# Moving the low-rank rate products and their sigmoids from the end of one half-step to the start of the next in the RWKV chunk stage, with the early tensor-engine and vector-engine work reordered around them

A Trainium2 kernel in raw Bass, reviewed for correctness before it was run.

## The reference

~~~python
import numpy as np
import jax
import jax.numpy as jnp
from jax import lax
D_MODEL = 1024
BATCH = 1
SEQ = 2048
DEPTH = 1
GRID_W = 64
CTX_LEN = 256
RET_HEAD_DIM = 128
RET_WIDTH = D_MODEL // 2
RET_HEADS = RET_WIDTH // RET_HEAD_DIM
RET_CHUNK = 128
RET_EPS = 1e-5
ROPE_BASE = 10000.0
RWKV_HEAD_DIM = 64
RWKV_WIDTH = D_MODEL // 2
RWKV_HEADS = RWKV_WIDTH // RWKV_HEAD_DIM
DECAY_LORA = 64
ICLR_LORA = 64
GATE_LORA = 128
RWKV_EPS = 64e-5
N_EXPERTS = 16
EXPERT_FF = 1024
CAPACITY_FACTOR = 2
N_MOD = 6
NORM_EPS = 1e-6
STATE_SIZES = (RET_WIDTH, RET_WIDTH, RWKV_WIDTH, RWKV_WIDTH, DECAY_LORA, ICLR_LORA)
QUERY_SIZES = (RET_WIDTH, RET_WIDTH, RWKV_WIDTH, GATE_LORA, 2 * D_MODEL)
STATE_COLS = sum(STATE_SIZES)
IN_COLS = STATE_COLS + sum(QUERY_SIZES)
SHIFT_STATE_COLS = 2 * RWKV_WIDTH + DECAY_LORA + ICLR_LORA
SHIFT_QUERY_COLS = RWKV_WIDTH + GATE_LORA
SHIFT_COLS = SHIFT_STATE_COLS + SHIFT_QUERY_COLS
kernel_name = 'hybrid_retention_rwkv7_ecmoe_dit_layer'
def _split(z, sizes):
    offs = np.cumsum((0,) + tuple(sizes))
    return [z[..., int(offs[i]):int(offs[i + 1])] for i in range(len(sizes))]
def _ident(a):
    return a
def _flip(a):
    return a[:, ::-1]
def _heads(a, dim):
    return a.reshape(a.shape[:-1] + (a.shape[-1] // dim, dim))
def _rmsnorm(x, g):
    xf = x.astype(jnp.float32)
    y = xf * lax.rsqrt(jnp.mean(xf * xf, axis=-1, keepdims=True) + NORM_EPS)
    return (y * g.astype(jnp.float32)).astype(x.dtype)
def _head_norm(x, eps):
    xf = x.astype(jnp.float32)
    mu = jnp.mean(xf, axis=-1, keepdims=True)
    var = jnp.mean(jnp.square(xf - mu), axis=-1, keepdims=True)
    y = (xf - mu) * lax.rsqrt(var + eps)
    return y.reshape(y.shape[:-2] + (-1,))
def _rope_2d(x):
    n = x.shape[1]
    t = jnp.arange(n)
    half = x.shape[-1] // 2
    nfreq = half // 2
    inv = ROPE_BASE ** (-jnp.arange(nfreq, dtype=jnp.float32) / nfreq)
    ang = jnp.concatenate([(t // GRID_W).astype(jnp.float32)[:, None] * inv,
                           (t % GRID_W).astype(jnp.float32)[:, None] * inv], axis=-1)
    cos = jnp.cos(ang)[None, :, None, :].astype(x.dtype)
    sin = jnp.sin(ang)[None, :, None, :].astype(x.dtype)
    x1, x2 = x[..., :half], x[..., half:]
    return jnp.concatenate([x1 * cos - x2 * sin, x1 * sin + x2 * cos], axis=-1)
def _centred_shift(p, mu):
    prev = jnp.pad(p[:, :-1], ((0, 0), (1, 0), (0, 0)))
    nxt = jnp.pad(p[:, 1:], ((0, 0), (0, 1), (0, 0)))
    return p + mu[0] * (prev - p) + mu[1] * (nxt - p)
def _retention_chunkwise(q, k, v, log_gamma, r0):
    b, t, h, _ = q.shape
    dv = v.shape[-1]
    n_chunks = t // RET_CHUNK
    lg = log_gamma.astype(jnp.float32)
    pos = jnp.arange(RET_CHUNK, dtype=jnp.float32)
    diff = pos[:, None] - pos[None, :]
    intra = jnp.where(diff >= 0, jnp.exp(lg[:, None, None] * jnp.maximum(diff, 0.0)), 0.0)
    cross = jnp.exp(lg[None, :] * (pos[:, None] + 1.0))
    tail = jnp.exp(lg[None, :] * (RET_CHUNK - 1.0 - pos[:, None]))
    chunk_decay = jnp.exp(lg * RET_CHUNK)
    def to_chunks(a):
        a = a.astype(jnp.float32).reshape(b, n_chunks, RET_CHUNK, h, a.shape[-1])
        return jnp.moveaxis(a, 1, 0)
    def step(r, xs):
        qc, kc, vc = xs
        s = jnp.einsum('bihd,bjhd->bhij', qc, kc) * intra
        o = (jnp.einsum('bhij,bjhe->bihe', s, vc)
             + jnp.einsum('bihd,bhde->bihe', qc, r) * cross[None, :, :, None])
        r = r * chunk_decay[None, :, None, None] + jnp.einsum('bjhd,bjhe->bhde', kc * tail[None, :, :, None], vc)
        return r, o
    r_final, o = lax.scan(step, r0.astype(jnp.float32), (to_chunks(q), to_chunks(k), to_chunks(v)))
    o = jnp.moveaxis(o, 0, 1).reshape(b, t, h, dv)
    return o.astype(v.dtype), r_final
def _retention_final_state(k, v, log_gamma):
    t = k.shape[1]
    w = jnp.exp(log_gamma[None, :] * (t - 1.0 - jnp.arange(t, dtype=jnp.float32)[:, None]))
    return jnp.einsum('bjhd,bjhe->bhde', k.astype(jnp.float32) * w[None, :, :, None], v.astype(jnp.float32))
def _rwkv7_scan(s0, w, k, v, kk, a, r=None):
    seq = [w, k, v, kk, a] + ([] if r is None else [r])
    xs = tuple(jnp.moveaxis(t.astype(jnp.float32), 1, 0) for t in seq)
    def step(s, xt):
        wt, kt, vt, kkt, at = xt[:5]
        sa = jnp.einsum('bhvk,bhk->bhv', s, -kkt)
        s = (s * wt[:, :, None, :] + sa[..., None] * (kkt * at)[:, :, None, :]
             + vt[..., None] * kt[:, :, None, :])
        if r is None:
            return s, None
        return s, jnp.einsum('bhvk,bhk->bhv', s, xt[5])
    s, ys = lax.scan(step, s0, xs)
    if r is None:
        return s, None
    return s, jnp.moveaxis(ys, 0, 1).astype(v.dtype)
def _side_state(h, lp, latent):
    z = h @ lp['w_in'][:, :STATE_COLS]
    ret_k, ret_v = _split(z[..., :2 * RET_WIDTH], (RET_WIDTH, RET_WIDTH))
    zr = _centred_shift(z[..., 2 * RET_WIDTH:], lp['rwkv_mu'][:, :SHIFT_STATE_COLS])
    k, v, wd, ad = _split(zr, (RWKV_WIDTH, RWKV_WIDTH, DECAY_LORA, ICLR_LORA))
    ret_k = _heads(ret_k, RET_HEAD_DIM) * (RET_HEAD_DIM ** -0.5)
    if latent:
        ret_k = _rope_2d(ret_k)
    kk = _heads(k * lp['rwkv_k_k'], RWKV_HEAD_DIM).astype(jnp.float32)
    kk = kk * lax.rsqrt(jnp.sum(kk * kk, axis=-1, keepdims=True) + 1e-12)
    u = lp['rwkv_w0'][:, None, None, :] + jnp.einsum('btr,drc->dbtc', jnp.tanh(wd), lp['rwkv_w2'])
    w = jnp.exp(-jnp.exp(-jax.nn.softplus(-u.astype(jnp.float32)) - 0.5))
    a = jax.nn.sigmoid(lp['rwkv_a0'][:, None, None, :] + jnp.einsum('btr,drc->dbtc', ad, lp['rwkv_a2']))
    k_dir = k[None] * (1.0 + (a - 1.0) * lp['rwkv_k_a'])
    return {'ret_k': ret_k, 'ret_v': _heads(ret_v, RET_HEAD_DIM), 'kk': kk,
            'w': _heads(w, RWKV_HEAD_DIM), 'a': _heads(a, RWKV_HEAD_DIM),
            'k': _heads(k_dir, RWKV_HEAD_DIM), 'v': _heads(v, RWKV_HEAD_DIM)}
def _side_query(h, lp, latent):
    z = h @ lp['w_in'][:, STATE_COLS:]
    ret_q, ret_g = _split(z[..., :2 * RET_WIDTH], (RET_WIDTH, RET_WIDTH))
    zr = _centred_shift(z[..., 2 * RET_WIDTH:2 * RET_WIDTH + SHIFT_QUERY_COLS], lp['rwkv_mu'][:, SHIFT_STATE_COLS:])
    r, gd = _split(zr, (RWKV_WIDTH, GATE_LORA))
    merge = z[..., 2 * RET_WIDTH + SHIFT_QUERY_COLS:]
    ret_q = _heads(ret_q, RET_HEAD_DIM)
    if latent:
        ret_q = _rope_2d(ret_q)
    return {'ret_q': ret_q, 'ret_g': ret_g, 'r': _heads(r, RWKV_HEAD_DIM),
            'rwkv_g': jax.nn.sigmoid(gd) @ lp['rwkv_g2'], 'merge': jax.nn.sigmoid(merge)}
def _branch_merge(ret_o, rwkv_o, st, qu, lp):
    dt = qu['ret_g'].dtype
    y_ret = (jax.nn.silu(qu['ret_g']) * (_head_norm(ret_o, RET_EPS) * lp['ret_gn_g']).astype(dt)) @ lp['w_br_ret']
    r_k = lp['rwkv_r_k'].reshape(RWKV_HEADS, RWKV_HEAD_DIM)
    bonus = jnp.sum(qu['r'][None] * st['k'] * r_k, axis=-1, keepdims=True).sum(0) * st['v']
    y_rw = (_head_norm(rwkv_o, RWKV_EPS) * lp['rwkv_ln_g'] + lp['rwkv_ln_b']).astype(dt)
    y_rw = ((y_rw + bonus.reshape(bonus.shape[:-2] + (-1,))) * qu['rwkv_g']) @ lp['w_br_rwkv']
    g_ret, g_rw = jnp.split(qu['merge'], 2, axis=-1)
    return (g_ret * y_ret + g_rw * y_rw) @ lp['w_out']
def _token_mixer(h_lat, h_ctx, lp, ctx_out):
    st_l = _side_state(h_lat, lp, True)
    qu_l = _side_query(h_lat, lp, True)
    st_c = _side_state(h_ctx, lp, False)
    qu_c = _side_query(h_ctx, lp, False) if ctx_out else None
    log_gamma = -jnp.exp(lp['ret_log_decay'].astype(jnp.float32))
    b = h_lat.shape[0]
    zero_ret = jnp.zeros((b, RET_HEADS, RET_HEAD_DIM, RET_HEAD_DIM), jnp.float32)
    zero_rw = jnp.zeros((b, RWKV_HEADS, RWKV_HEAD_DIM, RWKV_HEAD_DIM), jnp.float32)
    ret_l, rw_l, ret_c, rw_c = [], [], [], []
    for d, f in enumerate((_ident, _flip)):
        if ctx_out:
            o, r_state = _retention_chunkwise(f(qu_c['ret_q']), f(st_c['ret_k']), f(st_c['ret_v']), log_gamma[d], zero_ret)
            ret_c.append(f(o))
        else:
            r_state = _retention_final_state(f(st_c['ret_k']), f(st_c['ret_v']), log_gamma[d])
        o, _ = _retention_chunkwise(f(qu_l['ret_q']), f(st_l['ret_k']), f(st_l['ret_v']), log_gamma[d], r_state)
        ret_l.append(f(o))
        s_state, o = _rwkv7_scan(zero_rw, f(st_c['w'][d]), f(st_c['k'][d]), f(st_c['v']), f(st_c['kk']),
                                 f(st_c['a'][d]), f(qu_c['r']) if ctx_out else None)
        if ctx_out:
            rw_c.append(f(o))
        _, o = _rwkv7_scan(s_state, f(st_l['w'][d]), f(st_l['k'][d]), f(st_l['v']), f(st_l['kk']),
                           f(st_l['a'][d]), f(qu_l['r']))
        rw_l.append(f(o))
    y_lat = _branch_merge(ret_l[0] + ret_l[1], rw_l[0] + rw_l[1], st_l, qu_l, lp)
    y_ctx = _branch_merge(ret_c[0] + ret_c[1], rw_c[0] + rw_c[1], st_c, qu_c, lp) if ctx_out else None
    return y_lat, y_ctx
def _expert_choice_ffn(h, w_router, w_gate, w_up, w_down):
    b, n, d = h.shape
    cap = CAPACITY_FACTOR * n // N_EXPERTS
    aff = jax.nn.softmax((h @ w_router).astype(jnp.float32), axis=-1)
    gate, idx = lax.top_k(jnp.swapaxes(aff, 1, 2), cap)
    xg = jax.vmap(lambda hb, ib: hb[ib])(h, idx)
    hid = jax.nn.silu(jnp.einsum('becd,edf->becf', xg, w_gate)) * jnp.einsum('becd,edf->becf', xg, w_up)
    out = jnp.einsum('becf,efd->becd', hid, w_down) * gate[..., None].astype(h.dtype)
    return jax.vmap(lambda ob, ib: jnp.zeros((n, d), ob.dtype).at[ib.reshape(-1)].add(ob.reshape(-1, d)))(out, idx)
def setup_inputs(seed: int = 0) -> dict:
    key = jax.random.key(seed)
    ks = iter(jax.random.split(key, 32))
    f32 = jnp.float32
    def nrm(shape, scale):
        return scale * jax.random.normal(next(ks), shape, f32)
    L, D = DEPTH, D_MODEL
    ret_init = jnp.log(-jnp.log1p(-(2.0 ** (-5.0 - jnp.arange(RET_HEADS, dtype=f32)))))
    return {
        'x': nrm((BATCH, SEQ, D), 1.0),
        'c': nrm((BATCH, D), 1.0),
        'ctx': nrm((BATCH, CTX_LEN, D), 1.0),
        'c_ctx': nrm((D,), 1.0),
        'w_mod': nrm((L, D, N_MOD * D), 0.5 * D ** -0.5),
        'b_mod': nrm((L, N_MOD * D), 0.02),
        'norm_g': 1.0 + nrm((L, 4, D), 0.05),
        'w_in': nrm((L, D, IN_COLS), D ** -0.5),
        'ret_log_decay': ret_init[None, None, :] + nrm((L, 2, RET_HEADS), 0.1),
        'ret_gn_g': 1.0 + nrm((L, RET_WIDTH), 0.05),
        'rwkv_mu': jax.random.uniform(next(ks), (L, 2, SHIFT_COLS), f32, 0.0, 0.5),
        'rwkv_k_k': 0.85 + nrm((L, RWKV_WIDTH), 0.05),
        'rwkv_k_a': 1.0 + nrm((L, RWKV_WIDTH), 0.05),
        'rwkv_r_k': nrm((L, RWKV_WIDTH), 0.1),
        'rwkv_w0': jax.random.uniform(next(ks), (L, 2, RWKV_WIDTH), f32, -6.0, 0.0),
        'rwkv_w2': nrm((L, 2, DECAY_LORA, RWKV_WIDTH), 0.5 * DECAY_LORA ** -0.5),
        'rwkv_a0': nrm((L, 2, RWKV_WIDTH), 0.1),
        'rwkv_a2': nrm((L, 2, ICLR_LORA, RWKV_WIDTH), ICLR_LORA ** -0.5),
        'rwkv_g2': nrm((L, GATE_LORA, RWKV_WIDTH), GATE_LORA ** -0.5),
        'rwkv_ln_g': 1.0 + nrm((L, RWKV_WIDTH), 0.05),
        'rwkv_ln_b': nrm((L, RWKV_WIDTH), 0.02),
        'w_br_ret': nrm((L, RET_WIDTH, D), RET_WIDTH ** -0.5),
        'w_br_rwkv': nrm((L, RWKV_WIDTH, D), RWKV_WIDTH ** -0.5),
        'w_out': nrm((L, D, D), D ** -0.5),
        'w_router': nrm((L, D, N_EXPERTS), D ** -0.5),
        'w_gate': nrm((L, N_EXPERTS, D, EXPERT_FF), D ** -0.5),
        'w_up': nrm((L, N_EXPERTS, D, EXPERT_FF), D ** -0.5),
        'w_down': nrm((L, N_EXPERTS, EXPERT_FF, D), EXPERT_FF ** -0.5),
    }
def reference(x, c, ctx, c_ctx, w_mod, b_mod, norm_g, w_in, ret_log_decay, ret_gn_g, rwkv_mu,
              rwkv_k_k, rwkv_k_a, rwkv_r_k, rwkv_w0, rwkv_w2, rwkv_a0, rwkv_a2, rwkv_g2,
              rwkv_ln_g, rwkv_ln_b, w_br_ret, w_br_rwkv, w_out, w_router, w_gate, w_up, w_down):
    for l in range(DEPTH):
        last = l == DEPTH - 1
        lp = {'w_in': w_in[l], 'ret_log_decay': ret_log_decay[l], 'ret_gn_g': ret_gn_g[l],
              'rwkv_mu': rwkv_mu[l], 'rwkv_k_k': rwkv_k_k[l], 'rwkv_k_a': rwkv_k_a[l], 'rwkv_r_k': rwkv_r_k[l],
              'rwkv_w0': rwkv_w0[l], 'rwkv_w2': rwkv_w2[l], 'rwkv_a0': rwkv_a0[l], 'rwkv_a2': rwkv_a2[l],
              'rwkv_g2': rwkv_g2[l], 'rwkv_ln_g': rwkv_ln_g[l], 'rwkv_ln_b': rwkv_ln_b[l],
              'w_br_ret': w_br_ret[l], 'w_br_rwkv': w_br_rwkv[l], 'w_out': w_out[l]}
        ng = norm_g[l]
        sh1, sc1, g1, sh2, sc2, g2 = jnp.split((jax.nn.silu(c) @ w_mod[l] + b_mod[l])[:, None, :], N_MOD, axis=-1)
        csh1, csc1, cg1, csh2, csc2, cg2 = jnp.split(jax.nn.silu(c_ctx) @ w_mod[l] + b_mod[l], N_MOD, axis=-1)
        h_lat = _rmsnorm(x, ng[0]) * (1.0 + sc1) + sh1
        h_ctx = _rmsnorm(ctx, ng[0]) * (1.0 + csc1) + csh1
        y_lat, y_ctx = _token_mixer(h_lat, h_ctx, lp, not last)
        x = x + g1 * _rmsnorm(y_lat, ng[1])
        h2 = _rmsnorm(x, ng[2]) * (1.0 + sc2) + sh2
        x = x + g2 * _rmsnorm(_expert_choice_ffn(h2, w_router[l], w_gate[l], w_up[l], w_down[l]), ng[3])
        if not last:
            ctx = ctx + cg1 * _rmsnorm(y_ctx, ng[1])
            hc2 = _rmsnorm(ctx, ng[2]) * (1.0 + csc2) + csh2
            ctx = ctx + cg2 * _rmsnorm(_expert_choice_ffn(hc2, w_router[l], w_gate[l], w_up[l], w_down[l]), ng[3])
    return x
_drawn_inputs = setup_inputs
def setup_inputs(seed=0):
    import zlib
    import numpy as np
    out = dict(_drawn_inputs(seed))
    spreads = {}
    factors = {'rwkv_ln_b': 7.867, 'rwkv_a0': 3.592, 'rwkv_w2': 2.667}
    for name, (base, spread) in spreads.items():
        noise = np.random.default_rng([zlib.crc32(name.encode()), seed]).standard_normal(out[name].shape)
        drawn = base * np.exp(spread * noise) if base else spread * noise
        out[name] = jnp.asarray(drawn.astype(out[name].dtype))
    for name, factor in factors.items():
        out[name] = (out[name] * factor).astype(out[name].dtype)
    return out
~~~

## The kernel before

This version passed the check below.

Parts that the change does not touch are left out, as marked.

~~~python
from contextlib import ExitStack
import numpy as np
import concourse.bass as bass
from concourse import mybir
F32 = mybir.dt.float32
F32R = mybir.dt.float32r
BF16 = mybir.dt.bfloat16
I32 = mybir.dt.int32
U32 = mybir.dt.uint32
ALU = mybir.AluOpType
ACT = mybir.ActivationFunctionType
AX = mybir.AxisListType
P = 128
D = 1024
KT = D // P
CTX, LAT = 256, 2048
TOK = CTX + LAT
NT = TOK // P
CT = CTX // P
RH, RD = 4, 128
WH, WD = 8, 64
HALF = 512
NE, CAP, FF = 16, 256, 1024
MOD = 6 * D
EPS = 1e-6
RET_EPS, RWKV_EPS = 1e-5, 64e-5
DEC = float(np.exp(-0.5))
ds = bass.ds
Z_RK, Z_RV, Z_K, Z_V, Z_WA, Z_GD, Z_RQ, Z_R, Z_RG, Z_MG = 0, 4, 8, 12, 16, 17, 18, 22, 26, 30
NZ = 46
START = 1
class Room:
# ... lines 33 to 43 left out
    def sb(self, name, shape, dt=F32):
        return self.stack.enter_context(self.nc.sbuf_tensor(f"{self.tag}__{name}", list(shape), dt))
    def ps(self, name, shape, dt=F32):
        return self.stack.enter_context(self.nc.psum_tensor(f"{self.tag}__{name}", list(shape), dt))
    def sem(self, name, start=None):
        self.sems.append((self.nc.alloc_semaphore(f"{self.tag}__{name}"), self.start if start is None else start))
# ... lines 50 to 70 left out
def projection(nc, T):
    EARLY = 2 * D // 256
    LATE = 4 * D // 256
# ... lines 74 to 153 left out
def rwkv_channels(nc, T):
    W = TOK + 1
    SEGS = [(0, CTX, 0), (CTX + 1, W, CTX)]
    with Room(nc, "rch", start=0) as room:
# ... lines 158 to 164 left out
        X = [sb(f"X{u}", [P, W + 2]) for u in range(3)]
        Y = [sb(f"Y{u}", [P, W]) for u in range(2)]
# ... lines 167 to 182 left out
        BL = [(512 * b, min(512, W - 512 * b)) for b in range(5)]
        zT = T["zT"].rearrange("(n p) t -> n p t", p=P)
        tiled = {n: T[n].rearrange("(n p) t -> n p t", p=P) for n in ("kS", "kkn", "kka", "vS", "rS", "rrk", "gT")}
        JOBS = [("wa", 0, Z_WA, 8), ("gd", 0, Z_GD, 13)]
# ... lines 187 to 340 left out
def rwkv_chunks(nc, T):
    C = P
    NG, GH = 2, 4
    LEV = 6
    with Room(nc, "rwc") as room:
# ... lines 346 to 362 left out
        AR = [sb(f"AR{d}", [P, 4, 2, C]) for d in range(2)]
        beta, kappa = [sb(n, [P, 4, C]) for n in ("beta", "kappa")]
        BK = [sb(f"BK{d}", [P, WH, 4, C]) for d in range(2)]
# ... lines 366 to 368 left out
        R, U = sb("R", [P, HALF]), sb("U", [P, HALF])
        H = [sb(f"H{d}", [P, 4, WD]) for d in range(2)]
# ... lines 371 to 375 left out
        XB, TP, TTP = [[room.ps(f"{n}{g}", [P, 512]) for g in range(NG)] for n in ("XB", "TP", "TTP")]
        PB = [room.ps(f"PB{u}", [P, 512]) for u in range(2)]
        MB = (XB, PB, XB, TTP)
# ... lines 379 to 381 left out
        N = dict(um=1, am=1, m1=4, trm=3, bonm=1, t0m=2, xm=12, tm=12, ttm=12, em=2, gm=6, rhm=1, y1m=1, uum=1, ym=1, sm=1,
# ... lines 383 to 386 left out
        S = {n: sem(n) for n in N}
        y_out, b_out = sem("y_out"), sem("b_out")
        block = room.block()
        NLD = 8
# ... lines 391 to 397 left out
        def _(sp):
# ... lines 399 to 414 left out
            READERS = (("am", 1), ("kd1", 1), ("kd2", 1), ("bd", 1), ("al", 1), ("rho", 1), ("bonp", 1), ("trm", 3))
# ... lines 416 to 489 left out
                for g in range(NG):
                    gp.wait_ge(S["t32"], at("t32", g + 1) + START)
                    gp.wait_ge(S["ed"], at("ed", g + 1) + START)
                    gp.tensor_tensor(ImT[:, g, :, :], ident[:, None, :].to_broadcast([P, GH, C]), T32[:, g, :, :],
                                     ALU.subtract).then_inc(S["imt"], 1)
            halves(gp, prologue, body, lambda at: None)
        @block.scalar
        def _(act):
            cp = lambda out, in_, n: act.activation(out, in_, ACT.Copy).then_inc(S[n], 1)
            act.wait_ge(const_in, 16 * 14 + START)
            act.activation(identb[:, :], ident[:, :], ACT.Copy).then_inc(const_ok, 1)
            act.activation(firstb[:, :, :], first[:, :, :], ACT.Copy).then_inc(const_ok, 1)
            act.wait_ge(const_ok, 4 + START)
            def rates(d, at, ahead):
                act.wait_ge(S["um"], at("um", 1, ahead) + START)
                act.wait_ge(S["dd2"], at("dd2", 0, ahead) + START)
                act.activation(sg[:, :, :], f4(PB[0]), ACT.Sigmoid).then_inc(S["sgu"], 1)
                act.wait_ge(S["am"], at("am", 1, ahead) + START)
                act.wait_ge(S["bd"], at("bd", 0, ahead) + START)
                act.activation(av[:, :, :], f4(PB[1]), ACT.Sigmoid).then_inc(S["asg"], 1)
            def scales(d):
                return (D, DEC, D2, -DEC) if d == 0 else (D2, -DEC, D, DEC)
            def scale_bk(d, at, ahead):
                x1, s1, x2, s2 = scales(d)
                act.wait_ge(S["dd2"], at("dd2", 1, ahead) + START)
                act.wait_ge(S["kappad"], at("kappad", 0, ahead) + START)
                act.activation(e_bk[:, :, :], x1[:, :, :], ACT.Exp, scale=s1).then_inc(S["ebk"], 1)
            def scale_al(d, at, ahead):
                x1, s1, x2, s2 = scales(d)
                act.wait_ge(S["al"], at("al", 0, ahead) + START)
                act.activation(e_al[:, :, :], x2[:, :, :], ACT.Exp, scale=s2).then_inc(S["eal"], 1)
            def scale_rho(d, at, ahead):
                x1, s1, x2, s2 = scales(d)
                act.wait_ge(S["rho"], at("rho", 0, ahead) + START)
                act.activation(e_rho[:, :, :], x1[:, :, :], ACT.Exp, scale=-s1).then_inc(S["erho"], 1)
            def carry(d, at, ahead):
                act.wait_ge(S["fld"], at("fld", 1, ahead) + START)
                act.wait_ge(S["hup"], at("hup", 0, ahead - 1) + START if ahead else START)
                act.activation(F[:, :], fl[:, :], ACT.Exp, scale=-DEC).then_inc(S["fex"], 1)
            def starts(d, at, ahead):
                def half(g):
                    act.wait_ge(S["m1d"], at("m1d", GH * g + GH, ahead) + START)
                    cp(ATb[:, g, :, :], BK[d][:, GH * g:GH * g + GH, 0, :], "atb")
                def turned(j):
                    act.wait_ge(S["trm"], at("trm", j + 1, ahead) + START)
                    cp((beta_t, kappa_t, v_t)[j][d][:, :], PB[j % 2][:, :], "trc")
                half(0)
                turned(0)
                turned(1)
                turned(2)
                half(1)
                act.wait_ge(S["bonm"], at("bonm", 1, ahead) + START)
                act.wait_ge(b_out, at("bonc", 0, ahead) * 16 + START)
                cp(bo[:, :], PB[1][:, 0:8], "bonc")
            def prologue(at):
                rates(0, at, 0)
                scale_bk(0, at, 0)
                scale_al(0, at, 0)
                scale_rho(0, at, 0)
                carry(0, at, 0)
                starts(0, at, 0)
                rates(1, at, 1)
            def copies(l, at):
                for g in range(NG):
                    if l:
                        act.wait_ge(S["tm"], at("tm", 2 * (l - 1) + g + 1) + START)
                    else:
                        act.wait_ge(S["t0m"], at("t0m", g + 1) + START)
                    cp(Tb[:, g, :, :], f4(TP[g]), "tbc")
                if l:
                    for g in range(NG):
                        act.wait_ge(S["ttm"], at("ttm", 2 * (l - 1) + g + 1) + START)
                        cp(TTb[:, g, :, :], f4(TTP[g]), "ttc")
            def right_side(at):
                act.wait_ge(S["rhm"], at("rhm", 1) + START)
                act.wait_ge(S["uum"], at("uum") + START)
                cp(R[:, :], PB[0][:, :], "rhc")
            def solved(at):
                act.wait_ge(S["uum"], at("uum", 1) + START)
                act.wait_ge(S["sm"], at("sm") + START)
                cp(U[:, :], PB[1][:, :], "uc")
            def outputs(at):
                act.wait_ge(S["ym"], at("ym", 1) + START)
                act.wait_ge(y_out, at("yc") * 16 + START)
                cp(yo[:, :, :], f4(PB[0]), "yc")
            def body(i, d, at):
                e = 1 - d
                copies(0, at)
                copies(1, at)
                right_side(at)
                copies(2, at)
                copies(3, at)
                scale_bk(e, at, 1)
                copies(4, at)
                scale_al(e, at, 1)
                scale_rho(e, at, 1)
                carry(e, at, 1)
                copies(5, at)
                solved(at)
                act.wait_ge(S["gd"], at("gd", 6) + START)
                act.wait_ge(S["imt"], at("imt") + START)
                for g in range(NG):
                    act.wait_ge(S["tm"], at("tm", 11 + g) + START)
                    cp(T32[:, g, :, :], f4(TP[g]), "t32")
                outputs(at)
                for g in range(NG):
                    act.wait_ge(S["ttm"], at("ttm", 11 + g) + START)
                    cp(TT32[:, g, :, :], f4(TTP[g]), "tt32")
                act.wait_ge(S["sm"], at("sm", 1) + START)
                starts(e, at, 1)
                rates(d, at, 2)
            def epilogue(at):
                right_side(at)
                solved(at)
                outputs(at)
            halves(act, prologue, body, epilogue)
        @block.vector
        def _(ve):
            tt = ve.tensor_tensor
            ve.wait_ge(const_ok, 4 + START)
            def running(d, at, ahead):
                ve.wait_ge(S["sgu"], at("sgu", 1, ahead) + START)
                ve.wait_ge(S["dld"], at("dld", 0, ahead) + START)
                ve.wait_ge(S["fld"], at("fld", 0, ahead) + START)
                ve.tensor_tensor_scan(L[:, :, :].rearrange("p q t -> p (q t)"), scanm[:, :, :].rearrange("p q t -> p (q t)"),
                                      sg[:, :, :].rearrange("p q t -> p (q t)"), 0.0, ALU.mult, ALU.add).then_inc(S["scan"], 1)
            def key1(d, at, ahead):
                ve.wait_ge(S["asg"], at("asg", 1, ahead) + START)
                ve.wait_ge(S["bonp"], at("bonp", 0, ahead) + START)
                ve.scalar_tensor_tensor(kd[:, :, :], av[:, :, :], -1.0, ld[d]["kka"][:, :, :], ALU.add, ALU.mult).then_inc(S["kd1"], 1)
            def centred(d, at, ahead):
                ve.wait_ge(S["scan"], at("scan", 1, ahead) + START)
                for n in ("ebk", "eal", "erho"):
                    ve.wait_ge(S[n], at(n, 0, ahead) + START)
                tt(D[:, :, :], L[:, :, :], L[:, :, 63:64].to_broadcast([P, 4, C]), ALU.subtract).then_inc(S["dd"], 1)
            def key2(d, at, ahead):
                ve.wait_ge(S["kd1"], at("kd1", 1, ahead) + START)
                tt(kd[:, :, :], kd[:, :, :], ld[d]["kS"][:, :, :], ALU.add).then_inc(S["kd2"], 1)
            def exclusive(d, at, ahead):
                ve.wait_ge(S["dd"], at("dd", 1, ahead) + START)
                tt(D2[:, :, :], D[:, :, :], sg[:, :, :], ALU.subtract).then_inc(S["dd2"], 1)
            def removal(d, at, ahead):
                ve.scalar_tensor_tensor(bb[:, :, :], av[:, :, :], -1.0, ld[d]["kkn"][:, :, :], ALU.mult, ALU.mult).then_inc(S["bd"], 1)
            def carried(d, at, ahead):
                enter, leave = (L[:, :, 63], D[:, :, C - 1]) if d == 0 else (D[:, :, C - 1], L[:, :, 63])
                ve.wait_ge(S["dld"], at("dld", 0, ahead) + START)
                ve.wait_ge(S["fex"], at("fex", 0, ahead) + START)
                tt(fl[:, :], enter, dl[d][:, :], ALU.add).then_inc(S["fld"], 1)
                ve.wait_ge(S["fld"], at("fld", 1, ahead) + START)
                ve.tensor_copy(dl[d][:, :], leave).then_inc(S["dld"], 1)
            def scaled(d, at, ahead):
                ve.wait_ge(S["ebk"], at("ebk", 1, ahead) + START)
                ve.wait_ge(S["bd"], at("bd", 1, ahead) + START)
                ve.wait_ge(S["trm"], at("trm", 0, ahead) + START)
                tt(beta[:, :, :], bb[:, :, :], e_bk[:, :, :], ALU.mult).then_inc(S["betad"], 1)
                tt(kappa[:, :, :], kd[:, :, :], e_bk[:, :, :], ALU.mult).then_inc(S["kappad"], 1)
            def masked(q, d, at, ahead):
                ve.wait_ge(S["m1"], at("m1", q + 1, ahead) + START)
                for o in range(2):
                    tt(BK[d][:, 2 * q + o, :, :], f4(MB[q][o]), quad[:, d, :, :], ALU.mult).then_inc(S["m1d"], 1)
            def seeds(g, d, at, ahead):
                ve.wait_ge(S["atb"], at("atb", g + 1, ahead) + START)
                tt(Xb[:, g, :, :], ATb[:, g, :, :], firstb[:, d, None, :].to_broadcast([P, GH, C]), ALU.mult).then_inc(S["xb0"], 1)
                ve.wait_ge(S["xb0"], at("xb0", g + 1, ahead) + START)
                tt(TTb[:, g, :, :], Xb[:, g, :, :], identb[:, None, :].to_broadcast([P, GH, C]), ALU.add).then_inc(S["tt0"], 1)
            def starts(d, at, ahead, state=None):
                masked(0, d, at, ahead)
                masked(1, d, at, ahead)
                if state:
                    state()
                masked(2, d, at, ahead)
                seeds(0, d, at, ahead)
                masked(3, d, at, ahead)
                seeds(1, d, at, ahead)
            def levels(l, d, at):
                for g in range(NG):
                    ve.wait_ge(S["xm"], at("xm", 2 * l + g + 1) + START)
                    tt(Xb[:, g, :, :], f4(XB[g]), level[:, d, l, None, :].to_broadcast([P, GH, C]), ALU.mult).then_inc(S["xd"], 1)
            def errors(g, at):
                ve.wait_ge(S["em"], at("em", g + 1) + START)
                ve.wait_ge(S["imt"], at("imt") + START)
                tt(Er[:, g, :, :], f4(PB[1]), ImT[:, g, :, :], ALU.add).then_inc(S["ed"], 1)
            def refine(r, g, at):
                ve.wait_ge(S["gm"], at("gm", 2 * r + g + 1) + START)
                tt(Gr[:, g, :, :], f4(PB[1]), TT32[:, g, :, :], ALU.add).then_inc(S["gd"], 1)
            def prologue(at):
                for part in (running, key1, centred, key2, exclusive, removal, carried, scaled):
                    part(0, at, 0)
                starts(0, at, 0)
            def body(i, d, at):
                e = 1 - d
                def state():
                    ve.wait_ge(S["sm"], at("sm", 1) + START)
                    ve.wait_ge(S["fex"], at("fex", 1, 1) + START)
                    hb = Hb[e][:, :, :, :]
                    for o in range(2):
                        r = slice(64 * o, 64 * o + 64)
                        ins = tt(H[e][r, :, :], TP[0][r, 0:256].rearrange("p (q c) -> p q c", q=4), hb[r, :, o, :], ALU.add)
                    ins.then_inc(S["hadd"], 1)
                levels(0, d, at)
                running(e, at, 1)
                key1(e, at, 1)
                errors(0, at)
                levels(1, d, at)
                errors(1, at)
                centred(e, at, 1)
                key2(e, at, 1)
                levels(2, d, at)
                refine(0, 0, at)
                exclusive(e, at, 1)
                removal(e, at, 1)
                refine(0, 1, at)
                levels(3, d, at)
                refine(1, 0, at)
                carried(e, at, 1)
                refine(1, 1, at)
                levels(4, d, at)
                refine(2, 0, at)
                refine(2, 1, at)
                scaled(e, at, 1)
                levels(5, d, at)
                starts(e, at, 1, state)
                ve.wait_ge(S["hadd"], at("hadd", 1) + START)
                for o in range(2):
                    r = slice(64 * o, 64 * o + 64)
                    tt(Hb[e][r, :, o, :], H[e][r, :, :], F[r, :, None].to_broadcast([64, 4, WD]), ALU.mult).then_inc(S["hup"], 1)
            def epilogue(at):
                for g in range(NG):
                    errors(g, at)
                for r in range(3):
                    for g in range(NG):
                        refine(r, g, at)
            halves(ve, prologue, body, epilogue)
        @block.tensor
        def _(pe):
            mm = pe.matmul
            pe.wait_ge(const_in, 16 * 14 + START)
            pe.wait_ge(const_ok, 4 + START)
            def low_rank(d, at, ahead, i):
                pe.wait_ge(lds[d], i * (16 * NLD) + 16 * NLD + START)
                if ahead:
                    pe.wait_ge(S["trc"], at("trc", 0, ahead) + START)
                for q in range(4):
                    m = mm(f4(PB[0])[:, q, :], w2[:, d, q * P:q * P + P], wS[d][:, :], start=True, stop=True)
                m.then_inc(S["um"], 1)
                if ahead:
                    pe.wait_ge(S["bonc"], at("bonc", 0, ahead) + START)
                for q in range(4):
                    m = mm(f4(PB[1])[:, q, :], a2[:, d, q * P:q * P + P], aS[d][:, :], start=True, stop=True)
                m.then_inc(S["am"], 1)
            def pairs(q, d, at, ahead):
                for n in ("betad", "kappad", "al", "rho"):
                    pe.wait_ge(S[n], at(n, 1, ahead) + START)
                if q == 0 and ahead:
                    pe.wait_ge(S["xd"], at("xd", 0, ahead) + START)
                if q == 1 and ahead:
                    pe.wait_ge(S["yc"], at("yc", 0, ahead) + START)
                    pe.wait_ge(S["uc"], at("uc", 0, ahead) + START)
                if q == 1 and not ahead:
                    pe.wait_ge(S["asg"], at("asg", 1) + START)
                if q == 2:
                    pe.wait_ge(S["m1d"], at("m1d", 2, ahead) + START)
                if q == 3 and ahead:
                    pe.wait_ge(S["tt32"], at("tt32", 0, ahead) + START)
                for j, src in enumerate((beta, kappa)):
                    for o in range(2):
                        r = slice(64 * o, 64 * o + 64)
                        m = mm(MB[q][o][:, 256 * j:256 * j + 256], src[r, q, :], AR[d][r, q, :, :].rearrange("p a c -> p (a c)"),
                               start=True, stop=True)
                m.then_inc(S["m1"], 1)
            def turn(d, at, ahead):
                for j, src in enumerate((beta, kappa, ld[d]["vS"])):
                    if j < 2:
                        pe.wait_ge(S["m1d"], at("m1d", 3 + j, ahead) + START)
                    else:
                        pe.wait_ge(S["trc"], at("trc", 1, ahead) + START)
                    for q in range(4):
                        m = pe.transpose(f4(PB[j % 2])[:, q, :], src[:, q, :], ident[:, :])
                    m.then_inc(S["trm"], 1)
                pe.wait_ge(S["trc"], at("trc", 2, ahead) + START)
                pe.wait_ge(S["bonp"], at("bonp", 1, ahead) + START)
                for q in range(4):
                    m = mm(PB[1][:, 2 * q:2 * q + 2], bon[:, q, :], ones2[:, :], start=True, stop=True)
                m.then_inc(S["bonm"], 1)
            def prologue(at):
                low_rank(0, at, 0, 0)
                for q in range(4):
                    pairs(q, 0, at, 0)
                turn(0, at, 0)
                low_rank(1, at, 1, 0)
            def inverse_seed(at):
                pe.wait_ge(S["hadd"], at("hadd") + START)
                pe.wait_ge(S["t32"], at("t32") + START)
                for g in range(NG):
                    pe.wait_ge(S["tt0"], at("tt0", g + 1) + START)
                    for h in range(GH):
                        mm(f4(TP[g])[:, h, :], TTb[:, g, h, :], identb[:, :], start=(h == 0), stop=False, skip_group_check=True)
                    pe.wait_ge(S["m1d"], at("m1d", 8) + START)
                    mm(TTP[g][:, :], identb[:, :], TTb[:, g, :, :].rearrange("p h c -> p (h c)"), start=True, stop=False,
                       skip_group_check=True).then_inc(S["t0m"], 1)
            def couple(l, at):
                for g in range(NG):
                    pe.wait_ge(S["tbc"], at("tbc", 2 * l + g + 1) + START)
                    for h in range(GH):
                        m = mm(f4(XB[g])[:, h, :], ATb[:, g, h, :], Tb[:, g, h, :], start=True, stop=True)
                    m.then_inc(S["xm"], 1)
            def double(l, at):
                for g in range(NG):
                    pe.wait_ge(S["xd"], at("xd", 2 * l + g + 1) + START)
                    if l:
                        pe.wait_ge(S["ttc"], at("ttc", 2 * (l - 1) + g + 1) + START)
                    for h in range(GH):
                        m = mm(f4(TP[g])[:, h, :], TTb[:, g, h, :], Xb[:, g, h, :], start=False, stop=l == LEV - 1, skip_group_check=True)
                    m.then_inc(S["tm"], 1)
                    for h in range(GH):
                        m = mm(f4(TTP[g])[:, h, :], Xb[:, g, h, :], TTb[:, g, h, :], start=False, stop=l == LEV - 1, skip_group_check=True)
                    m.then_inc(S["ttm"], 1)
            def right_side(e, at):
                pe.wait_ge(S["sgu"], at("sgu", 1, 1) + START)
                pe.wait_ge(S["hup"], at("hup") + START)
                pe.wait_ge(S["trc"], at("trc") + START)
                for q in range(4):
                    mm(f4(PB[0])[:, q, :], AR[e][:, q, 0, :], Hb[e][:, q, :, :].rearrange("p o c -> p (o c)"), start=(q == 0), stop=False,
                       skip_group_check=True)
                for n in range(WH):
                    m = mm(PB[0][:, WD * n:WD * n + WD], BK[e][:, n, 2, :], v_t[e][:, WD * n:WD * n + WD], start=False, stop=True,
                           skip_group_check=True)
                m.then_inc(S["rhm"], 1)
            def errors(g, e, at):
                if g == 0:
                    pe.wait_ge(S["asg"], at("asg", 1, 1) + START)
                    pe.wait_ge(S["t32"], at("t32") + START)
                else:
                    pe.wait_ge(S["ed"], at("ed", 1) + START)
                for h in range(GH):
                    m = mm(f4(PB[1])[:, h, :], BK[e][:, GH * g + h, 0, :], T32[:, g, h, :], start=True, stop=True)
                m.then_inc(S["em"], 1)
            def refine(r, g, at):
                if r == 0 and g == 0:
                    pe.wait_ge(S["ed"], at("ed", 2) + START)
                    pe.wait_ge(S["tt32"], at("tt32") + START)
                else:
                    pe.wait_ge(S["gd"], at("gd", 2 * r + g) + START)
                for h in range(GH):
                    m = mm(f4(PB[1])[:, h, :], Er[:, g, h, :], (Gr if r else TT32)[:, g, h, :], start=True, stop=True)
                m.then_inc(S["gm"], 1)
            def outputs1(e, at):
                pe.wait_ge(S["rhc"], at("rhc", 1) + START)
                for q in range(4):
                    mm(f4(PB[0])[:, q, :], Hb[e][:, q, :, :].rearrange("p o c -> p (o c)"), AR[e][:, q, 1, :], start=(q == 0), stop=False,
                       skip_group_check=True)
                for n in range(WH):
                    r = slice(64 * (n % 2), 64 * (n % 2) + 64)
                    m = mm(f4(PB[0])[r, n // 2, :], v_t[e][:, WD * n:WD * n + WD], BK[e][:, n, 3, :], start=False, stop=False,
                           skip_group_check=True)
                m.then_inc(S["y1m"], 1)
            def solve(at):
                pe.wait_ge(S["gd"], at("gd", 6) + START)
                for n in range(WH):
                    m = mm(PB[1][:, WD * n:WD * n + WD], Gr[:, n // GH, n % GH, :], R[:, WD * n:WD * n + WD], start=True, stop=True)
                m.then_inc(S["uum"], 1)
            def outputs2(e, at):
                pe.wait_ge(S["uc"], at("uc", 1) + START)
                for n in range(WH):
                    r = slice(64 * (n % 2), 64 * (n % 2) + 64)
                    m = mm(f4(PB[0])[r, n // 2, :], U[:, WD * n:WD * n + WD], BK[e][:, n, 1, :], start=False, stop=True,
                           skip_group_check=True)
                m.then_inc(S["ym"], 1)
            def state(e, at):
                pe.wait_ge(S["t32"], at("t32", 1) + START)
                for key, val in ((kappa_t, v_t[e]), (beta_t, U)):
                    for n in range(WH):
                        r, c = slice(64 * (n % 2), 64 * (n % 2) + 64), slice(WD * (n // 2), WD * (n // 2) + WD)
                        at_n = slice(WD * n, WD * n + WD)
                        m = mm(TP[0][r, c], key[e][:, at_n], val[:, at_n], start=(key is kappa_t and n < 2), stop=key is beta_t,
                               skip_group_check=True)
                m.then_inc(S["sm"], 1)
            def body(i, d, at):
                e = 1 - d
                inverse_seed(at)
                couple(0, at)
                right_side(e, at)
                double(0, at)
                errors(0, e, at)
                couple(1, at)
                errors(1, e, at)
                double(1, at)
                outputs1(e, at)
                for l in (2, 3, 4):
                    couple(l, at)
                    refine(l - 2, 0, at)
                    double(l, at)
                    refine(l - 2, 1, at)
                couple(5, at)
                solve(at)
                double(5, at)
                outputs2(e, at)
                pairs(0, e, at, 1)
                state(e, at)
                for q in range(1, 4):
                    pairs(q, e, at, 1)
                turn(e, at, 1)
                low_rank(d, at, 2, i + 1)
            def epilogue(at):
                right_side(1, at)
                errors(0, 1, at)
                errors(1, 1, at)
                outputs1(1, at)
                for r in range(3):
                    for g in range(NG):
                        refine(r, g, at)
                solve(at)
                outputs2(1, at)
            halves(pe, prologue, body, epilogue)
def rwkv_output(nc, T):
    NL, B = LAT // P, 4
    with Room(nc, "rwo") as room:
        sb, sem = room.sb, room.sem
        ident, ln, eps = sb("ident", [P, P]), sb("ln", [P, 2, 4]), sb("eps", [P, 1])
        spread = sb("spread", [2 * WH, 4, P])
        y, v, g, w = [[sb(f"{n}{u}", s) for u in range(B)] for n, s in (
            ("y", [P, 2, 4, P]), ("v", [P, 4, P]), ("g", [P, 4, P]), ("w", [P, 4, P]))]
        b = [sb(f"b{u}", [P, 2, WH]) for u in range(B)]
        ys, yn, wn, wb, wg = [[sb(f"{n}{u}", [P, 4, P]) for u in range(2)] for n in ("ys", "yn", "wn", "wb", "wg")]
        bT = [sb(f"bT{u}", [2 * WH, P]) for u in range(2)]
        st6, mv, sd, rs, nm = [[sb(f"{n}{u}", s) for u in range(2)] for n, s in (
            ("st6", [P, WH, 6]), ("mv", [P, WH, 2]), ("sd", [P, WH]), ("rs", [P, WH]), ("nm", [P, WH]))]
        sp_, yp, bp = [[room.ps(f"{n}{u}", [P, 4, P]) for u in range(2)] for n in ("ysp", "yp", "bp")]
        bt = room.ps("bt", [P, 512])
        y_in, rows_in, w_out = [[sem(f"{n}{u}") for u in range(B)] for n in ("y_in", "rows_in", "w_out")]
        (const_in, eps_ok, ys_ok, s_turned, bn, aggr, rooted, rec, nm_ok, yn_ok, y_turned, bt_turned, bt_ok, b_spread, wn_ok, wb_ok, wg_ok, w_ok) = [
            sem(n) for n in ("const_in", "eps_ok", "ys_ok", "s_turned", "bn", "aggr", "rooted", "rec", "nm_ok", "yn_ok", "y_turned", "bt_turned",
                             "bt_ok", "b_spread", "wn_ok", "wb_ok", "wg_ok", "w_ok")]
        block = room.block()
        row = lambda t, n, lo=0: t[:, lo + n * P:lo + (n + 1) * P].rearrange("(q p) t -> p q t", p=P)
        @block.sync
        def _(sp):
            def load_y(n):
                for d in range(2):
                    sp.dma_start(y[n % B][:, d, :, :], row(T["y"][d], n, CTX)).then_inc(y_in[n % B], 16)
            def load(n):
                for d in range(2):
                    sp.dma_start(b[n % B][:, d, :], T["bonus"][d, CTX + n * P:CTX + (n + 1) * P, :]).then_inc(rows_in[n % B], 16)
                sp.dma_start(v[n % B][:, :, :], row(T["vS"], n, CTX)).then_inc(rows_in[n % B], 16)
                sp.dma_start(g[n % B][:, :, :], row(T["gT"], n)).then_inc(rows_in[n % B], 16)
            load_y(0)
            sp.dma_start(ident[:, :], T["ident"]).then_inc(const_in, 16)
            sp.dma_start(spread[:, :, :], T["spread"]).then_inc(const_in, 16)
            with nc.allow_non_contiguous_dma("channel parameters over partitions"):
                for j, n in enumerate(("rwkv_ln_g", "rwkv_ln_b")):
                    sp.dma_start(ln[:, j, :], T[n].rearrange("a (t p) -> p (a t)", p=P)).then_inc(const_in, 16)
            load(0)
            for n in range(1, B):
                load_y(n)
                load(n)
            for n in range(NL + 1):
                if n + B < NL:
                    sp.wait_ge(ys_ok, n + 1 + START)
                    load_y(n + B)
                if n:
                    sp.wait_ge(w_ok, n + START)
                    sp.dma_start(row(T["ywT"], n - 1), w[(n - 1) % B][:, :, :]).then_inc(w_out[(n - 1) % B], 16)
                    if n - 1 + B < NL:
                        load(n - 1 + B)
# ... lines 954 to 1080 left out
def branch_products(nc, T):
    W, NB, NM, NS, NG = 512, LAT // 512, KT, 4, 4
# ... lines 1083 to 1202 left out
def mixer_output(nc, T):
    NL, NW = LAT // P, 6
# ... lines 1205 to 1446 left out
def choose(nc, T):
    SEG = LAT // 8
    ROUNDS = 15
    HI, LO, NF = 32, 8, 5
    MAGIC = 1.5 * 2.0 ** 23
    with Room(nc, "cho") as room:
        sb, sem = room.sb, room.sem
        A = sb("A", [P, SEG])
# ... lines 1455 to 1622 left out
def experts(nc, T):
    NC, W = 6, 512
    ALL = NE * NC
    ZEROED = 8 * (LAT // P)
# ... lines 1627 to 1837 left out
def output(nc, T):
    NL, B, W = LAT // (2 * P), 4, 2
# ... lines 1840 to 1908 left out
def norm_rows(nc, T, ident, pick, rowmod, scale, biasT, cond, hT):
    NX, KA = 3, 6
    EARLY, LATE = 2 * D // 256, 4 * D // 256
# ... lines 1912 to 2041 left out
def project(nc, T, hT):
    with Room(nc, "zp") as r2:
# ... lines 2044 to 2051 left out
        BLOCKS = [(0, CTX)] + [(CTX + 512 * b, 512) for b in range(4)]
        RUNS = [(0, 18, 0, ACT.Copy), (18, 8, 1, ACT.Copy), (26, 4, 1, ACT.Silu), (30, 16, 1, ACT.Sigmoid)]
# ... lines 2054 to 2120 left out
def retention(nc, T):
    C, NB = P, 8
    KS = RD ** -0.5
    LAST = NT - 1
# ... lines 2125 to 2559 left out
def shape_constants():
# ... lines 2561 to 2565 left out
    out["cosT"] = np.tile(np.cos(ang).T, (2, 1)).astype(f)
    out["sinT"] = np.tile(np.sin(ang).T, (2, 1)).astype(f)
# ... lines 2568 to 2581 left out
    out["pick2"] = np.tile(np.eye(32, 2, dtype=f), (4, 1))
    out["pick16"] = np.tile(np.eye(32, NE, dtype=f), (4, 1))
# ... lines 2584 to 2589 left out
    out["ident2"] = np.tile(np.eye(64, dtype=f), (2, 1))
# ... lines 2591 to 2601 left out
    out["iota"] = np.tile(np.arange(CAP, dtype=f), (P, 1))
    out["bits"] = np.tile(np.arange(1, 4, dtype=np.int32)[None, :] << np.arange(28, -1, -2, dtype=np.int32)[:, None], (P, 1, 1))
# ... lines 2604 to 2608 left out
INPUTS = ("c", "c_ctx", "b_mod", "norm_g", "ret_log_decay", "ret_gn_g", "rwkv_mu", "rwkv_k_k", "rwkv_k_a", "rwkv_r_k", "rwkv_w0",
          "rwkv_w2", "rwkv_a0", "rwkv_a2", "rwkv_g2", "rwkv_ln_g", "rwkv_ln_b", "w_br_ret", "w_br_rwkv", "w_out", "w_router")
SCRATCH = {"mod_rows": [2, MOD], "zT": [NZ * P, TOK], "kS": [HALF, TOK], "kkn": [HALF, TOK], "kka": [HALF, TOK], "vS": [HALF, TOK],
# ... lines 2612 to 2629 left out
STAGES = (projection, rwkv_channels, rwkv_chunks, retention, rwkv_output,
          branch_products, mixer_output, choose, experts, output)
def build(nc, arrays):
    T = {n: nc.dram_tensor(f"in_{n}", list(v.shape), I32 if v.dtype == np.int32 else F32, kind="ExternalInput").ap()
         for n, v in arrays.items()}
    for n, shape in SCRATCH.items():
        T[n] = nc.dram_tensor(f"s_{n}", shape, F32).ap()
    T["slots"] = nc.dram_tensor("s_slots", [NE, CAP], I32).ap()
    T["out"] = nc.dram_tensor("out", [LAT, D], F32, kind="ExternalOutput").ap()
# ... lines 2639 to 2650 left out
~~~

## The change

The chunk stage is software-pipelined: each half inverts one direction's matrix, finishes the other direction's previous chunk and prepares that direction's next chunk. The change takes the decay and in-context-rate products (`low_rank`) and their sigmoids (`rates`) off the end of a half and issues them at the start of the half that uses them. There they fill the wait for the first `Tb` copies. `double(0)` and `couple(1)` move ahead of `right_side` and `errors`, and the vector engine takes `levels(1)` before `errors(0)`, so that the inverse's dependency chain advances earlier.

~~~diff
--- before.py
+++ after.py
@@ -547,9 +547,8 @@
                 scale_al(0, at, 0)
                 scale_rho(0, at, 0)
                 carry(0, at, 0)
                 starts(0, at, 0)
-                rates(1, at, 1)
             def copies(l, at):
                 for g in range(NG):
                     if l:
                         act.wait_ge(S["tm"], at("tm", 2 * (l - 1) + g + 1) + START)
@@ -574,8 +573,9 @@
                 cp(yo[:, :, :], f4(PB[0]), "yc")
             def body(i, d, at):
                 e = 1 - d
                 copies(0, at)
+                rates(e, at, 1)
                 copies(1, at)
                 right_side(at)
                 copies(2, at)
                 copies(3, at)
@@ -596,9 +596,8 @@
                     act.wait_ge(S["ttm"], at("ttm", 11 + g) + START)
                     cp(TT32[:, g, :, :], f4(TTP[g]), "tt32")
                 act.wait_ge(S["sm"], at("sm", 1) + START)
                 starts(e, at, 1)
-                rates(d, at, 2)
             def epilogue(at):
                 right_side(at)
                 solved(at)
                 outputs(at)
@@ -688,10 +687,10 @@
                     ins.then_inc(S["hadd"], 1)
                 levels(0, d, at)
                 running(e, at, 1)
                 key1(e, at, 1)
+                levels(1, d, at)
                 errors(0, at)
-                levels(1, d, at)
                 errors(1, at)
                 centred(e, at, 1)
                 key2(e, at, 1)
                 levels(2, d, at)
@@ -775,9 +774,8 @@
                 low_rank(0, at, 0, 0)
                 for q in range(4):
                     pairs(q, 0, at, 0)
                 turn(0, at, 0)
-                low_rank(1, at, 1, 0)
             def inverse_seed(at):
                 pe.wait_ge(S["hadd"], at("hadd") + START)
                 pe.wait_ge(S["t32"], at("t32") + START)
                 for g in range(NG):
@@ -866,15 +864,16 @@
                 m.then_inc(S["sm"], 1)
             def body(i, d, at):
                 e = 1 - d
                 inverse_seed(at)
+                low_rank(e, at, 1, i + d)
                 couple(0, at)
+                double(0, at)
+                couple(1, at)
                 right_side(e, at)
-                double(0, at)
                 errors(0, e, at)
-                couple(1, at)
+                double(1, at)
                 errors(1, e, at)
-                double(1, at)
                 outputs1(e, at)
                 for l in (2, 3, 4):
                     couple(l, at)
                     refine(l - 2, 0, at)
@@ -888,9 +887,8 @@
                 state(e, at)
                 for q in range(1, 4):
                     pairs(q, e, at, 1)
                 turn(e, at, 1)
-                low_rank(d, at, 2, i + 1)
             def epilogue(at):
                 right_side(1, at)
                 errors(0, 1, at)
                 errors(1, 1, at)
~~~

## The check

The check is the build for the chip, then a run in the instruction-level simulator with its race detector on. The run must end, and the outputs must be finite and agree with the reference within bounds. The ways it can end:

A. it passes
B. a data race: two accesses to the same memory (SBUF, PSUM or DRAM) that nothing orders, a PSUM bank conflict among them
C. a semaphore race: a wait that different increments can meet, or an increment or clear that is not ordered with a wait and can change what the wait sees
D. deadlock or hang: instructions wait on each other for ever, whether the build finds the cycle, the simulator stops, or the run times out
E. NaN or inf turns up in an output or on the way
F. wrong values: finite, but they differ from the reference by more than the check allows
G. a read of memory that was never written or still holds another tile's data, or an access out of bounds
H. the build refuses the kernel: no space, an operand or instruction that the hardware rules do not allow, or a check of the builder such as low-precision accumulation
I. the chip stops the program with an error

## The review, before the run

The waits use `at(name, k, ahead)`, which reads as (halves done + ahead)·N[name] + k. The surviving calls confirm this. `rates(1, at, 1)` in the old prologue and `rates(d, at, 2)` in the old body chain only under that rule. ACT's epilogue wait on `at("rhm", 1)` is sound only if the epilogue's base is B, the number of halves run.

**Steady state**
- Chunk index: `low_rank(e, at, 1, i + d)` gives direction 1 load i in body(i,0), and direction 0 load i+1 in body(i,1). These are the loads the old code used.
- PB[0]: `low_rank` waits for `trc` at (0,1), which is all three turned copies. ACT's sigmoid then reads the bank, and `right_side` waits for `sgu` at (1,1) before overwriting it. This is ordered.
- PB[1]: `low_rank` waits for `bonc`, ACT reads, and `errors(0)` waits for `asg` at (1,1). This is ordered.
- sg and av: `rates` waits for `dd2` and `bd` at (0,1), the previous readers. Both were produced in the previous half or the prologue.
- XB and Xb: `couple(1)` follows `double(0)`, which waited on `xd` for both groups, so level 0 has been read. `levels(1)` waits for `xm` from `couple(1)`, so `double(0)` has finished with Xb.
- Engine order inside a body:
  - PE runs seed, low_rank, couple 0, double 0, couple 1, right_side, errors 0, double 1, errors 1, outputs1.
  - ACT runs copies 0, rates, copies 1, right_side, copies 2.
  - VE runs levels 0, running, key1, levels 1, errors 0, errors 1.
  - Each wait points at earlier work, so there is no cycle within a trip.
- Loads: the `am` reader of a chunk still completes before the load that refills its buffer.
- Shapes, dtypes, accumulation flags and arithmetic are unchanged.

**Ends of the pipeline (least trust)**

The old code produced `sgu` and `asg` twice in the prologue (`rates(0, at, 0)` and `rates(1, at, 1)`) and once per half. That is B + 2 in all.

The new code produces them once in the prologue and once per half, which is B + 1. ACT's epilogue holds only `right_side`, `solved` and `outputs`, so it adds none.

The PE epilogue is unchanged. It calls `right_side(1, at)`, whose first line is `pe.wait_ge(S["sgu"], at("sgu", 1, 1) + START)`. With base B this asks for B + 2 + START, while the semaphore stops at B + 1 + START.

If B = 2·NT = 36, the wait is for 39 and the value reached is 38. Before the change the last body's `rates(d, at, 2)` supplied exactly that last increment. `errors(0, 1, at)` has the same shortfall on `asg`.

Inside a body the `ahead=1` wait is right, because that half's own `rates(e, at, 1)` satisfies it. In the epilogue no such call exists.

PE therefore stops at its first epilogue wait. ACT then waits for `rhm`, and VE's `errors(0, at)` waits for `em`. The room never ends.

The prologue end is fine. Body(0,0) makes the same `low_rank(1, at, 1, 0)` call that the prologue made.

A secondary doubt is the tail load. The old last `low_rank(1, at, 2, i + 1)` also waited for `lds[1]`. The visible PE code no longer waits for that final load, so it could be in flight when the room closes. The hang comes before that point.

Chances: A 4%, B 2%, C 1%, D 90%, E 0.5%, F 1%, G 0.5%, H 0.5%, I 0.5%.

Forecast: D

## The result

The version deadlocked.

~~~text
DeadlockException: Deadlock detected!
simulate(): machine quiescent with 5 timeline(s) still parked — deadlock:
  core 0 I-3899: parked on SemWait { wait: SyncWait { sync_type: semaphore, id: 154, ant_name: Some("rwc__yc"), wait_mode: sem_ge_imm, wait_value: Some(38), wait_reg: None }, receive_overhead_ns: 0 }
  core 0 I-4341: parked on SemWait { wait: SyncWait { sync_type: semaphore, id: 116, ant_name: Some("rwc__rhm"), wait_mode: sem_ge_imm, wait_value: Some(38), wait_reg: None }, receive_overhead_ns: 4 }
  core 0 I-4723: parked on SemWait { wait: SyncWait { sync_type: semaphore, id: 114, ant_name: Some("rwc__em"), wait_mode: sem_ge_imm, wait_value: Some(74), wait_reg: None }, receive_overhead_ns: 11 }
  core 0 I-5737: parked on SemWait { wait: SyncWait { sync_type: semaphore, id: 144, ant_name: Some("rwc__sgu"), wait_mode: sem_ge_imm, wait_value: Some(39), wait_reg: None }, receive_overhead_ns: 12 }
  core 0 I-5837: parked on SemWait { wait: SyncWait { sync_type: semaphore, id: 96, ant_name: Some("barrier_Pool_Activation_PE_DVE_SP_gather"), wait_mode: sem_ge_imm, wait_value: Some(4), wait_reg: None }, receive_overhead_ns: 8 }
  The program has branches, so an instruction said to be still to come may never run.
  Core 0: PE is stuck at I-5737 (EventSemaphore, just before kernel.py:810): rwc__sgu (Sem144) is 38 and must be >= 39. Everything found on this core that adds to it has run; ACT I-4211 (Activation, kernel.py:506) is the last in program order.
  Core 0: DVE is stuck at I-4723 (EventSemaphore, just before kernel.py:670): rwc__em (Sem114) is 73 and must be >= 74. PE I-5755 (Matmult, kernel.py:823) would add 1, but comes 17 instructions after I-5737, where PE is stuck; 1 more instruction would add to it.
  Core 0: SP is stuck at I-3899 (DMACopy, kernel.py:440): rwc__yc (Sem154) is 37 and must be >= 38. ACT I-4348 (Activation, kernel.py:498) would add 1, but comes 5 instructions after I-4341, where ACT is stuck.
  Core 0: PL is stuck at I-5837 (EventSemaphore, just before kernel.py:41): barrier_Pool_Activation_PE_DVE_SP_gather (Sem96) is 0 and must be >= 4. SP I-5834 (Drain) would add 1, but comes 4 instructions after I-3899, where SP is stuck; 91 more instructions would add to it.
  Core 0: ACT is stuck at I-4341 (EventSemaphore, just before kernel.py:498): rwc__rhm (Sem116) is 37 and must be >= 38. PE I-5749 (Matmult, kernel.py:813) would add 1, but comes 12 instructions after I-5737, where PE is stuck.
~~~

## The repair

A later version passed the same check. Against the failing version:

~~~diff
--- before.py
+++ after.py
@@ -796,32 +796,32 @@
                     pe.wait_ge(S["xd"], at("xd", 2 * l + g + 1) + START)
                     if l:
                         pe.wait_ge(S["ttc"], at("ttc", 2 * (l - 1) + g + 1) + START)
                     for h in range(GH):
                         m = mm(f4(TP[g])[:, h, :], TTb[:, g, h, :], Xb[:, g, h, :], start=False, stop=l == LEV - 1, skip_group_check=True)
                     m.then_inc(S["tm"], 1)
                     for h in range(GH):
                         m = mm(f4(TTP[g])[:, h, :], Xb[:, g, h, :], TTb[:, g, h, :], start=False, stop=l == LEV - 1, skip_group_check=True)
                     m.then_inc(S["ttm"], 1)
-            def right_side(e, at):
-                pe.wait_ge(S["sgu"], at("sgu", 1, 1) + START)
+            def right_side(e, at, ahead=1):
+                pe.wait_ge(S["sgu"], at("sgu", 1, ahead) + START)
                 pe.wait_ge(S["hup"], at("hup") + START)
                 pe.wait_ge(S["trc"], at("trc") + START)
                 for q in range(4):
                     mm(f4(PB[0])[:, q, :], AR[e][:, q, 0, :], Hb[e][:, q, :, :].rearrange("p o c -> p (o c)"), start=(q == 0), stop=False,
                        skip_group_check=True)
                 for n in range(WH):
                     m = mm(PB[0][:, WD * n:WD * n + WD], BK[e][:, n, 2, :], v_t[e][:, WD * n:WD * n + WD], start=False, stop=True,
                            skip_group_check=True)
                 m.then_inc(S["rhm"], 1)
-            def errors(g, e, at):
+            def errors(g, e, at, ahead=1):
                 if g == 0:
-                    pe.wait_ge(S["asg"], at("asg", 1, 1) + START)
+                    pe.wait_ge(S["asg"], at("asg", 1, ahead) + START)
                     pe.wait_ge(S["t32"], at("t32") + START)
                 else:
                     pe.wait_ge(S["ed"], at("ed", 1) + START)
                 for h in range(GH):
                     m = mm(f4(PB[1])[:, h, :], BK[e][:, GH * g + h, 0, :], T32[:, g, h, :], start=True, stop=True)
                 m.then_inc(S["em"], 1)
             def refine(r, g, at):
                 if r == 0 and g == 0:
                     pe.wait_ge(S["ed"], at("ed", 2) + START)
@@ -883,21 +883,23 @@
                 solve(at)
                 double(5, at)
                 outputs2(e, at)
                 pairs(0, e, at, 1)
                 state(e, at)
                 for q in range(1, 4):
                     pairs(q, e, at, 1)
                 turn(e, at, 1)
             def epilogue(at):
-                right_side(1, at)
-                errors(0, 1, at)
-                errors(1, 1, at)
+                pe.wait_ge(S["trc"], at("trc", 3) + START)
+                pe.wait_ge(S["bonc"], at("bonc", 1) + START)
+                right_side(1, at, 0)
+                errors(0, 1, at, 0)
+                errors(1, 1, at, 0)
                 outputs1(1, at)
                 for r in range(3):
                     for g in range(NG):
                         refine(r, g, at)
                 solve(at)
                 outputs2(1, at)
             halves(pe, prologue, body, epilogue)
 def rwkv_output(nc, T):
     NL, B = LAT // P, 4
~~~

## Which parts matter

Each of these was run through the same check:

- only the part of the repair at lines 805 to 806 (from `def right_side(e, at):`) of the failing version: deadlocked, as before
- only the part of the repair at lines 816 to 818 (from `def errors(g, e, at):`) of the failing version: deadlocked, as before
- the repair without its part at lines 892 to 894 (from `right_side(1, at)`) of the failing version: deadlocked, as before

## Why

**The fault.** The change removed one half's worth of `sgu` and `asg` increments and left the epilogue's waits as they were. It deleted `rates(1, at, 1)` from ACT's prologue and moved the in-body call from `rates(d, at, 2)` to `rates(e, at, 1)`. `right_side` still begins with `pe.wait_ge(S["sgu"], at("sgu", 1, 1) + START)`, and PE's epilogue still called `right_side(1, at)`.

**The arithmetic.** The definition of `at` is left out. The values fit (halves done + ahead) · N + k, with N = 1 for `sgu`. There are 2 · NT = 36 halves, and the semaphores start at START = 1.

- Before: 2 increments in the prologue and 36 in the bodies, so `sgu` ends at 39.
- After: 1 in the prologue and 36 in the bodies, so it ends at 38.
- Epilogue wait: 36 + 1 + 1 + START = 39.

The tool reports the same: "rwc__sgu (Sem144) is 38 and must be >= 39. Everything found on this core that adds to it has run".

**The order.** In ACT's code the last `rates` stands in the last body, ahead of ACT's epilogue, and has run. In PE's code the unmet wait opens the epilogue. No increment remains.

- ACT's epilogue wait on `rhm` (37 of 38) needs a PE matmul 12 instructions after the stuck wait.
- DVE's `errors(0, at)` wait on `em` (73 of 74) needs one 17 instructions after it.
- SP waits for `yc`, which ACT would add after its own stuck wait.
- Pool waits at the barrier.

All four follow from PE's stop. This is a missing increment, not a cycle.

**The repair.** `ahead=1` becomes a parameter of `right_side` and of `errors`, and the epilogue passes 0. The `sgu` wait is then 36 + 0 + 1 + START = 38, which is the count reached. This cures the fault. The last sigmoid that reads PB[0] is the one in the last body, and the wait still covers it. `errors(0, 1, at)` had the same shortfall on `asg` by count. A version with only `sgu` mended was not run.

The two added waits, `at("trc", 3)` and `at("bonc", 1)`, restore something else the move took away. In a body, `low_rank` waits for the turned copies and the bonus copy before PE overwrites PB[0] and PB[1]. The old last body ended with such a `low_rank`. Now none stands between the last `turn` and the epilogue.

- For PB[1], the epilogue's `errors` shows no other wait that covers ACT's last `bonc` copy.
- For PB[0], the `hup` wait seems to cover the copies already. DVE's last `hup` comes after `seeds(1, ...)`, which waits for an `atb` copy that ACT issues after all three turned copies.

Lowering the two counts without these waits was not run.

**What the part runs decide.** Either signature alone deadlocks, because the default of 1 keeps the old wait. Both signatures without the epilogue hunk deadlock for the same reason. So the epilogue hunk is necessary to this repair. The runs do not separate its four effects: the `sgu` count, the `asg` count, the `trc` wait and the `bonc` wait.

**Not involved.** The new places of `double(0)`, `couple(1)`, `right_side`, `errors` and the vector engine's `levels(1)`, and the index `i + d`, stand unchanged in the version that passed.

## On a chip

A chip would hang too, since by the code no instruction remains that could raise `sgu` from 38 to 39. The Trainium skill, page "Debugging Trainium Hangs", names unsatisfiable semaphore waits as a cause of kernel hangs, which end as an execution timeout. No chip run is shown.

## The review in hindsight

The forecast was right. The deciding step was to count producers over prologue, bodies and epilogue separately: "B + 2 in all" before and "B + 1" after, against a wait for B + 2 + START. Its figures of 39 and 38, PE as the engine whose wait nothing can meet, and `rhm` and `em` as what ACT and VE wait for all match the message.

There is one real gap. Under "Steady state" it relied on `low_rank` waiting for `trc` and `bonc` to protect PB[0] and PB[1]. It did not ask what gives that protection in the epilogue, which has no `low_rank`. The repair adds exactly those two waits there. At least for PB[1], the shown code has nothing else that covers ACT's last bonus copy, so mending the counts alone could have left a second hazard (not run).

The doubt about the tail load is not borne out as a failure of this check. The repaired version adds no `lds` wait and passes.

## What to carry to other kernels

When a pipelined step moves from the end of one trip to the start of the next, recount its increments over prologue, bodies and epilogue, and compare the total with every wait, the epilogue's included. A helper shared by body and epilogue may carry an offset that only the body can meet: here `ahead=1` asked for 39 where 38 was the last value. Also list the waits that the moved step performed for others, since an epilogue that no longer follows it may need them written out.
